# A change to a kernel

A Trainium2 kernel in raw Bass. Each change is traced through the code before it is run; then its result is given, and at the end why.

## The inputs

From the reference program:

~~~python
D_MODEL = 2048
BATCH = 1
SEQ = 256
DEPTH = 1
DEC_BATCH = 8
DEC_SEQ = 8
PAST_LEN = 2048
PAGE_SIZE = 128
MIX = D_MODEL
HEAD_DIM = 64
ATT_WIDTH = MIX // 2
N_HEADS = ATT_WIDTH // HEAD_DIM
SSM_WIDTH = MIX // 4
SSM_GROUP = 16
N_SSM_GROUPS = SSM_WIDTH // SSM_GROUP
SSM_STATE = 64
CONV_CH = MIX // 4
CONV_K = 3
ATT_PATTERNS = ((128, 1), (512, 4), (2048, 16))
ATT_SPAN = 128
ATT_BLOCK = 128
ATT_MAX_WINDOW = 2048
D_FF = -(-8 * D_MODEL // (3 * 256)) * 256
IN_COLS = 3 * ATT_WIDTH + SSM_WIDTH + 3 * CONV_CH
SPLITS = (ATT_WIDTH, 2 * ATT_WIDTH, 3 * ATT_WIDTH, 3 * ATT_WIDTH + SSM_WIDTH,
          3 * ATT_WIDTH + SSM_WIDTH + CONV_CH, 3 * ATT_WIDTH + SSM_WIDTH + 2 * CONV_CH)
DT_MIN = 0.001
DT_MAX = 0.1
RMS_EPS = 1e-6
NEG = -1e30
kernel_name = 'hymba_s5_shortconv_dilated_swa_step'
~~~

The reference program's inputs, by name, type and shape:

~~~text
x_prompt: float32 [1, 256, 2048]
x_sample: float32 [8, 8, 2048]
cache_kv: float32 [1, 8, 2048, 2, 16, 64]
state_conv: float32 [1, 8, 2, 512]
state_ssm_re: float32 [1, 8, 32, 64]
state_ssm_im: float32 [1, 8, 32, 64]
g_mix_norm: float32 [1, 2048]
w_in: float32 [1, 2048, 5120]
ssm_a_re: float32 [1, 32, 64]
ssm_a_im: float32 [1, 32, 64]
ssm_log_dt: float32 [1, 32]
ssm_b_re: float32 [1, 32, 64, 16]
ssm_b_im: float32 [1, 32, 64, 16]
ssm_c_re: float32 [1, 32, 16, 64]
ssm_c_im: float32 [1, 32, 16, 64]
ssm_d: float32 [1, 32, 16]
ssm_w_glu: float32 [1, 512, 512]
ssm_b_glu: float32 [1, 512]
conv_w: float32 [1, 3, 512]
g_out: float32 [1, 2048]
w_out: float32 [1, 2048, 2048]
g_ffn_norm: float32 [1, 2048]
w_gate: float32 [1, 2048, 5632]
w_up: float32 [1, 2048, 5632]
w_down: float32 [1, 5632, 2048]
g_final: float32 [2048]
~~~

## The kernel

This version passes the check below. Parts that the changes do not touch are left out, as marked.

~~~python
import math
from contextlib import ExitStack
import concourse.bass as bass
import numpy as np
from concourse import mybir
ALU = mybir.AluOpType
ACT = mybir.ActivationFunctionType
AX = mybir.AxisListType
F32 = mybir.dt.float32
F32R = mybir.dt.float32r
I32 = mybir.dt.int32
ds = bass.ds
P = 128
D_MODEL, SEQ, DEC_BATCH, DEC_SEQ, PAST_LEN = 2048, 256, 8, 8, 2048
NT = SEQ + DEC_BATCH * DEC_SEQ
KT = D_MODEL // P
N_HEADS, HEAD_DIM = 16, 64
ATT_WIDTH = N_HEADS * HEAD_DIM
SSM_WIDTH = CONV_CH = 512
SSM_GROUP, SSM_STATE = 16, 64
N_GROUPS = SSM_WIDTH // SSM_GROUP
ST = N_GROUPS * SSM_STATE // P
# ... lines 23 to 37 left out
KEY_TILES = (KEYS_OLD + 512) // P
NKEYS = KEY_TILES * P + DEC_BATCH * DEC_SEQ
KU = 2 * P
KN = KEY_TILES * P // KU
TB = 16
KV = 8
UNIT = 1024
RAW, SPL = 4, 2
RAW_FROM, RAW_TO = 24, 96
U_IN, U_DOWN = D_MODEL // 256, D_FF // 256
N_IN = IN_COLS // 512 * U_IN
# ... lines 49 to 52 left out
SLOTS = N_IN + 16
BT_SLOT, VN_SLOT = 18, 56
LATE_SLOTS = (57, 61)
LATE = len(LATE_SLOTS)
# ... lines 57 to 72 left out
def constants():
# ... lines 74 to 78 left out
    first = log_mask(multiplicity(q - np.arange(P)[None, :]))
    second = log_mask(multiplicity(q + P - np.arange(2 * P)[None, :]))
    keep = np.ones((P, SL), np.float32)
    keep[:, 0] = 0
    keep[:, SEQ::STEP1] = 0
    return np.concatenate([np.eye(P, dtype=np.float32), past, new.reshape(P, -1), first, second, keep], axis=1)
# ... lines 85 to 89 left out
V_MIX, V_OUT, V_FFN, V_FIN, V_D, V_GLU, V_CW = 0, 16, 32, 48, 64, 68, 72
V_ARE, V_AIM, V_DT = 84, 100, 116
V_END = 132
def raw_place(u):
    return u % (RAW - 1) if RAW_FROM <= u < RAW_TO else u % RAW
# ... lines 95 to 98 left out
class Steps:
    def __init__(self, eng, sem):
        self.eng, self.sem, self.done, self.it, self.per = eng, sem, 0, None, 0
    def value(self):
        return self.done if self.it is None else self.it * self.per + self.done
    def __call__(self, ins, wait=True):
# ... lines 105 to 109 left out
        self.it, self.per, self.start = it, per, self.done
# ... lines 111 to 113 left out
        self.it = None
def build(nc, a, o):
    with ExitStack() as ctx:
# ... lines 117 to 127 left out
        TILE = NT * 4
# ... lines 129 to 136 left out
        ones = keep.take("ones", [P, P])
# ... lines 138 to 143 left out
        decay = keep.take("decay", [P, ST])
# ... lines 145 to 164 left out
        xh = at("xh", [P, KT, NT], F32R, XN0)
        xl = at("xl", [P, KT, NT], F32R, XN0 + KT * TILE)
# ... lines 167 to 172 left out
        raw = ring.take("raw", [P, RAW, UNIT])
        whi = ring.take("whi", [P, SPL, UNIT], F32R)
        wlo = ring.take("wlo", [P, SPL, UNIT], F32R)
# ... lines 176 to 181 left out
        base1 = powers_place.take("base1", [P, 2, ST, TB])
        base16 = powers_place.take("base16", [P, 2, ST, TB + 1])
# ... lines 184 to 198 left out
        cmat = upper.take("cmat", [P, 2, ST, 32])
        ho = upper.take("ho", [P, 2, ST, STEP1])
# ... lines 201 to 205 left out
        btmp = early.take("btmp", [P, 4, ST, 32])
        hbs = [hb, hb_odd, hb_third, hb_more]
        params = Region(early.end, early.end + 4 * NKEYS)
        par = params.take("par", [P, 15 + 1, ST])
        pari = params.take("pari", [P, ST], I32)
        h0 = params.take("h0", [P, 2, ST, DEC_BATCH])
        ptmp_made = params.take("ptmp_made", [P, 2, SEQ])
        bmat = at("bmat", [P, 2, ST, 32], F32, params.end)
        xadd = at("xadd", [P, 4, NT], F32, END - 8 * TILE)
        hh = at("hh", [P, FT, NT], F32R, H0)
        hl = at("hl", [P, FT, NT], F32R, H0 + FT * TILE)
        hm = at("hm", [P, FT, NT], F32, H0 + FT * TILE)
        hu = at("hu", [P, FT, NT], F32, H0)
        sq = at("sq", [P, KT, NT], F32, H0 + (FT + KT) * TILE)
        ps = ctx.enter_context(nc.psum_tensor("ps", [P, 8, 512], F32))
# ... lines 221 to 227 stand in the diff
        o_scaled o_turned o_moved late_done late_added
        vs_done vs_moved ps_done ps_masked ps_max pp_exp pp_norm ppt_done ppt_moved po_done po_moved
        tab_ready tab_copied dec_ready x_proj x_moved x_rot x_scan ssm_h c_done y_acc state_done y_glu glu_done glu_sig y_gated
        a_hi a_lo a_gain u_turned hb_pair
        conv_taps cu_ready conv_kept conv_done m_ready pool_step dve_step
        h_gate h_ready h_hi h_lo last_bank x_last sq_tile y_gain y_first y_ready""".split()
        names += [f"x_in{i}" for i in range(U_IN)] + [f"x_back{i}" for i in range(4)]
        names += [f"raw_in{i}" for i in range(RAW)] + [f"kv_in{i}" for i in range(KV)]
        S = {n: ctx.enter_context(nc.semaphore(n)) for n in names}
        RAW_IN = [S[f"raw_in{i}"] for i in range(RAW)]
# ... lines 238 to 240 left out
        GEMMS = {"gu": (a["w_gu"], N_IN + N_OUT, D_FF // 512, U_IN, 2),
                 "dn": (a["w_dn"], N_IN + N_OUT + N_GU, 2, U_DOWN, 2 + D_FF // 512)}
        def weight(u):
            if u < N_IN:
                return a["w_in"][8 * BLOCKS[u // 8] + u % 8, :, :]
            u -= N_IN
            if u < 16:
                return a["w_out"][8 * (u % 8 // 2) + (6, 0)[u // 8] + u % 2, :, :]
            return a["w_out"][8 * ((u - 16) // 4) + 2 + u % 4, :, :]
        def kv_place(n):
            return kv[:, n % KV, :] if n % KV < KV - 1 else raw[:, RAW - 1, :]
# ... lines 252 to 255 left out
        Y_DVE = ((4, 1), (5, 1), (6, 2), (8, 2), (10, 2), (12, 2), (14, 2))
# ... lines 257 to 265 left out
        def scan_slot(i, part):
            start = sum(SCAN_TIME[SCAN0:]) * (5 * i + part) // (5 * ST)
            return next(s for s in range(SCAN0, SCAN_END) if sum(SCAN_TIME[SCAN0:s + 1]) > start)
        def scan_parts(s):
            return [(i, part) for i in range(ST) for part in range(5) if scan_slot(i, part) == s]
        def projected(s):
            return [i for i in range(ST) if scan_slot(i - (i < PAIRED and i % 2), 0) == s]
# ... lines 273 to 282 left out
        def fills(s):
            middle, end = [], []
            for i in range(ST):
                if scan_slot(i, 4) + 2 == s and i % 4 == 3:
# ... lines 287 to 323 left out
        KV_ORDER, KV_SLOT = [], []
        for s in range(SLOTS):
            here = [("k", b, i, half) for i in range(KN) for b in batches(s, i) for half in range(2)]
# ... lines 327 to 349 left out
        for s in range(SLOTS):
            for part in fills(s):
                for bank, key in part:
# ... lines 353 to 356 left out
        def _(sy):
            def unit(u):
                if raw_last(u) is not None:
                    sy.wait_ge(S["w_lo"], RAW + raw_last(u) + 1)
                if u >= RAW_TO and raw_place(u) == RAW - 1:
                    sy.wait_ge(S["v_used"], KEY_TILES * DEC_BATCH)
                sy.dma_start(raw[:, raw_place(u), :], weight(u)).then_inc(RAW_IN[raw_place(u)], 16)
            def load_kv(n):
# ... lines 365 to 373 left out
                elif n == KV - 1:
                    sy.wait_ge(S["w_lo"], RAW + RAW_FROM)
                kind, b, i, half = KV_ORDER[n]
                src = a["ck"][KN * b + i, :, ATT_WIDTH * half:ATT_WIDTH * half + ATT_WIDTH] if kind == "k" else a["cv"][KEY_TILES * b + i, :, :]
                sy.dma_start(kv_place(n), src).then_inc(KV_IN[n % KV], 16)
            def load_x(c):
                sy.dma_start(x1[:, 4 * c:4 * c + 4, :], a["xt"][:, 4 * c:4 * c + 4, :]).then_inc(S[f"x_back{c}"], 16)
            def at_slot(s):
# ... lines 382 to 400 left out
                if s == PROMPT0 - 3:
                    sy.wait_ge(S["dec_ready"], ST)
                    sy.wait_ge(S["tab_ready"], ST)
                    sy.dma_start(pmask[:], a["consts"][:, C_PROMPT:C_KEEP]).then_inc(S["pmask_in"], 16)
                if s == PROMPT0 + 3:
                    sy.wait_ge(S["c_done"], ST)
                    sy.wait_ge(S["state_done"], ST)
# ... lines 408 to 421 left out
                if s == SLOTS - 2:
                    sy.wait_ge(S["conv_kept"], 2)
                    sy.dma_start(o["conv"], halo[:]).then_inc(S["conv_stored"], 16)
            sy.dma_start(vec[:], a["vecs"]).then_inc(S["vec_in"], 16)
            sy.dma_start(x1[:, 0, :], a["xt"][:, 0, :]).then_inc(S["x_tile"], 16)
            half = slice(UNIT // 2, UNIT)
            sy.dma_start(raw[:, 0, half], weight(0)[:, half]).then_inc(RAW_IN[0], 16)
# ... lines 429 to 435 stand in the diff
                for u in range(RAW, N_IN + N_OUT):
                    if max(u - (RAW + 2 if u < RAW_FROM else RAW if u <= RAW_TO + RAW - 1 else RAW + 1), 0) == s:
                        unit(u)
                for n in range(len(KV_ORDER)):
                    if (KV0 + n if n < KV else KV_SLOT[n - KV]) == s:
                        load_kv(n)
            def weights(which):
                src, first, pairs, units, _ = GEMMS[which]
                with sy.Fori(0, pairs) as it:
                    for j in range(2 * units):
                        sy.wait_ge(S["w_lo"], it * (2 * units) + (first + j + 1))
                        sy.dma_start(raw[:, j % RAW, :], src[ds(it * (2 * units) + j, 1), :, :].rearrange("a p n -> p (a n)")) \
                            .then_inc(RAW_IN[j % RAW], 16)
            weights("gu")
            weights("dn")
            for name, pieces, n in (("y_ready", Y_DVE, 0), ("y_ready", Y_DVE, 2), ("y_first", Y_POOL, 0), ("y_ready", Y_DVE, 4), ("y_first", Y_POOL, 1),
                                    ("y_ready", Y_DVE, 6)):
                first, tiles = pieces[n]
                sy.wait_ge(S[name], n + 1)
                sy.dma_start(o["y"][:, first:first + tiles, :], yout[:, first:first + tiles, :]).then_inc(S["stored"], 16)
# ... lines 456 to 461 left out
        def _(act):
# ... lines 463 to 469 left out
            def gained_high(first, c, n=4):
                for i in range(n * c, n * c + n):
                    act.activation(xh[:, i, :], x1[:, i, :], ACT.Copy, scale=vec[:, first + i:first + i + 1]).then_inc(S["m_hi"], 1)
            def x_high(j):
                act.wait_ge(S[f"x_in{j}"], 16)
                gained_high(V_MIX, j, 2)
            def high(u):
                act.wait_ge(RAW_IN[raw_place(u)], 16 * raw_count(u))
                act.wait_ge(S["unit_done"], u + 1)
                act.activation(whi[:, u % SPL, :], raw[:, raw_place(u), :], ACT.Copy).then_inc(S["w_hi"], 1)
            def sample_tables(i):
                if i >= 2:
                    act.wait_ge(S["ssm_h"], i - 1)
                for j in range(2):
                    last = act.activation(tab[:, i % 2, j, SEQ:NT].rearrange("p (b s) -> p b s", s=DEC_SEQ),
                                          base1[:, j, i:i + 1, 0:DEC_SEQ].to_broadcast([P, DEC_BATCH, DEC_SEQ]), ACT.Copy)
                last.then_inc(S["tab_copied"], 1)
            def decays(i):
                if i:
                    act.wait_ge(S["x_scan"], i)
                act.activation(dec[:], keep_m[:], ACT.Copy, scale=decay[:, i:i + 1]).then_inc(S["dec_ready"], 1)
            def mixed_high(first, tile):
                for c in range(NC):
                    act.wait_ge(S["m_ready"], (0 if first == ZU else NC) + c + 1)
                    act.activation(xh[:, tile + c, :], z[:, first + c, :], ACT.Copy).then_inc(S["m_hi"], 1)
            def queries(b):
# ... lines 496 to 500 left out
                for e in range(2):
                    h = slice(64 * e, 64 * e + 64)
                    for i in range(2):
                        act.activation(qst[h, b % 2, i:NF:2, 16 * i + 8 * e:16 * i + 8 * e + 8],
                                       z[h, ZQ + i:ZQ + NF:2, SEQ + 8 * b:SEQ + 8 * b + 8], ACT.Copy).then_inc(S["q_ready"], 1)
# ... lines 506 to 508 left out
            def probabilities(b, g):
# ... lines 510 to 514 left out
                act.activation(ptk[:, 4 * g:4 * g + w + new, :].rearrange("p a n -> p (a n)"), ps[:, bank, 0:(w + new) * P], ACT.Copy) \
                    .then_inc(S["pt_moved"], 1 + new)
                if g == 2 and b < LATE:
                    if b == 0:
                        act.wait_ge(S["x_rot"], PAIRED)
                    act.activation(ptk_late[b][:], ps[:, bank, 256:384], ACT.Copy).then_inc(S["pt_moved"], 1)
            def scale_output(b):
# ... lines 522 to 525 left out
                act.activation(osb_late[:, b, :] if b < LATE else osb[:], ps[:, 4, 0:2 * P], ACT.Copy, scale=rsum[:, 1, b:b + 1]).then_inc(S["o_scaled"], 1)
            def move_output(b):
                act.wait_ge(S["o_turned"], TURNS.index(b) + 1)
                bank = 7 if b < LATE else 4
                for e in range(2):
                    for i in range(2):
                        src = ps[64 * e:64 * e + 64, bank, P * i:P * i + P].rearrange("p (c n) -> p c n", n=32)
                        act.activation(z[64 * e:64 * e + 64, ZQ + i:ZQ + NF:2, SEQ + 8 * b:SEQ + 8 * b + 8],
                                       src[:, :, 16 * i + 8 * e:16 * i + 8 * e + 8], ACT.Copy).then_inc(S["o_moved"], 1)
# ... lines 535 to 541 left out
            def prompt_probabilities(r):
                for n, e in enumerate(turn_order(r)):
# ... lines 544 to 546 left out
                    act.activation(ptp[:, e], ps[:, 6 + e, 0:3 * P], ACT.Copy).then_inc(S["ppt_moved"], 1)
            def att_high(i):
                if i == 0:
                    act.wait_ge(S["po_moved"], NF)
                    act.wait_ge(S["v_stored"], 16)
                    act.wait_ge(S["k_stored"], 16)
                gain = V_OUT + 4 + i
                act.activation(ah[:, i, 0:SEQ], z[:, ZQ + i, 0:SEQ], ACT.Copy, scale=vec[:, gain:gain + 1]).then_inc(S["a_hi"], 1)
            half = slice(0, UNIT // 2)
# ... lines 556 to 570 stand in the diff
                    x_high(s + 3)
                if s == GLU0 - 1:
                    act.wait_ge(S["y_acc"], NC)
                    for c in range(NC):
                        act.activation(z[:, ZU + c, :], z[:, ZU + c, :], ACT.Gelu_apprx_tanh).then_inc(S["y_glu"], 1)
                if GLU0 <= s < GLU0 + NC:
# ... lines 577 to 582 left out
                for i in projected(s):
# ... lines 584 to 587 left out
                    act.activation((xs if bank == 6 else xs_odd)[:], ps[:, bank:bank + 2, 0:NT], ACT.Copy).then_inc(S["x_moved"], 1)
                high(s + 2)
                if s == N_IN - 2:
                    act.wait_ge(S["unit_done"], SPL + N_IN - 2)
                    mixed_high(ZU, 8)
                if s == SCAN0 - 1:
                    act.wait_ge(S["early_done"], 1)
# ... lines 595 to 605 stand in the diff
                    act.wait_ge(S["sin_ready"], 2)
                    act.activation(par[:, 14:16, :], par[:, 12:14, :], ACT.Sin).then_inc(S["sin_done"], 1)
                for k, at in enumerate((8, SUM_SSM, SUM_CONV)):
                    if s == at:
                        root(k)
                if s == SUM_SSM - 1:
# ... lines 612 to 633 left out
                for r in prompt_pair(s - 2, 0):
                    act.wait_ge(S["po_done"], r + 1)
                    act.activation(z[:, ZQ + r, 0:SEQ], ps[:, 5, 0:SEQ], ACT.Copy).then_inc(S["po_moved"], 1)
                for r in prompt_pair(s, 1):
                    prompt_probabilities(r)
                    act.wait_ge(S["vs_done"], r + 1)
                    act.activation(vs[:].rearrange("p a n -> p (a n)"), ps[:, 5, 0:2 * P], ACT.Copy).then_inc(S["vs_moved"], 1)
                if s == VN_SLOT:
                    act.wait_ge(S["vn_done"], 1)
                    act.activation(vn[:], ps[:, 7, :], ACT.Copy).then_inc(S["vn_moved"], 1)
# ... lines 644 to 648 left out
                    act.activation(sqa[:, :, SEQ:NT], z[:, ZQ:ZQ + NF, SEQ:NT], ACT.Square).then_inc(S["sq_ready"], 1)
                if s == SAMPLE_SLOT + 1:
                    act.wait_ge(S["a_gain"], 1)
                    act.activation(ah[:, :, SEQ:NT], zg[:], ACT.Copy).then_inc(S["a_hi"], 1)
                for b in batches(s, -1):
# ... lines 654 to 659 stand in the diff
            for u in range(SLOTS + 2, N_IN + N_OUT):
                high(u)
                j = u - SLOTS
                if j == 5:
                    root(3)
# ... lines 665 to 668 left out
            def split(which, it, j):
                _, first, _, units, _ = GEMMS[which]
                act.wait_ge(RAW_IN[j % RAW], it * (16 * 2 * units // RAW) + 16 * raw_count(first + j))
                act.wait_ge(S["unit_done"], it * (2 * units) + (first + j + 1))
                act.activation(whi[:, j % SPL, :], raw[:, j % RAW, :], ACT.Copy).then_inc(S["w_hi"], 1)
# ... lines 674 to 676 left out
            def h_high(it):
                act.wait_ge(S["h_ready"], it + 1)
                act.activation(hh[:, ds(it * 4, 4), :], hm[:, ds(it * 4, 4), :], ACT.Copy).then_inc(S["h_hi"], 1)
# ... lines 680 to 700 left out
            def final_gain(tiles):
                for i in tiles:
                    gain = V_FIN + i
                    act.activation(yout[:, i, :], x1[:, i, :], ACT.Copy, scale=vec[:, gain:gain + 1]).then_inc(S["y_gain"], 1)
# ... lines 705 to 719 left out
            act.activation(rtmp[:, 8:9], ones[:, 0:1], ACT.Sqrt)
# ... lines 721 to 729 left out
            act.wait_ge(S["rstd_spread"], 2)
            act.activation(rstd[:], ps[:, 4, 0:NT], ACT.Copy).then_inc(S["rstd_copied"], 1)
            for n in (1, 3, 5):
                first, tiles = Y_DVE[n]
                act.wait_ge(S["y_ready"], n + 1)
                act.dma_start(o["y"][:, first:first + tiles, :], yout[:, first:first + tiles, :]).then_inc(S["stored"], 16)
        @block.vector
        def _(dve):
            v = nc.vector
            dve.sem_inc(S["w_lo"], RAW)
            v.memset(whi[:, 1, 0:512].bitcast(F32), 1.0).then_inc(S["ones_set"], 1)
            v.memset(ones[:], 1.0).then_inc(S["ones_set"], 1)
# ... lines 742 to 765 left out
            def gained_low(first, before, c, n=4):
                for i in range(n * c, n * c + n):
                    dve.wait_ge(S["m_hi"], before + i + 1)
                    v.scalar_tensor_tensor(out=xl[:, i, :], in0=x1[:, i, :], scalar=vec[:, first + i:first + i + 1],
                                           in1=xh[:, i, :].bitcast(F32), op0=ALU.mult, op1=ALU.subtract).then_inc(S["m_lo"], 1)
            def low(u):
                dve.wait_ge(S["w_hi"], u + 1)
                v.tensor_tensor(wlo[:, u % SPL, :], raw[:, raw_place(u), :], whi[:, u % SPL, :].bitcast(F32), ALU.subtract) \
                    .then_inc(S["w_lo"], 1)
            def evict(u, n):
# ... lines 776 to 778 left out
                else:
                    dve.wait_ge(S["unit_done"], SPL + u + 1)
                bank = first_bank(group) + n
                if u < N_IN:
                    if BLOCKS[group] == 2:
                        dve.wait_ge(S["x_proj"], ST)
                    if BLOCKS[group] == 0:
                        dve.wait_ge(S["c_done"], ST)
# ... lines 787 to 811 left out
            def scan(i, part):
                c_, s_ = (tab[:, i % 2, j:j + 1, :].to_broadcast([P, 2, NT]) for j in range(2))
                if part == 0:
# ... lines 815 to 820 left out
                if part == 1:
                    dve.wait_ge(S["x_rot"], i + 1)
                    step(v.tensor_tensor(tm[:, 0], tm[:, 0], tm[:, 3], ALU.add), wait=False)
                    step(v.tensor_tensor(tm[:, 1], tm[:, 1], tm[:, 2], ALU.subtract))
                    step(v.tensor_tensor(tm[:, 0:2, SEQ:NT:DEC_SEQ], tm[:, 0:2, SEQ:NT:DEC_SEQ], ho[:, :, i, 1:STEP1], ALU.add))
                if part == 2:
# ... lines 827 to 829 left out
                if part == 3:
# ... lines 831 to 833 left out
                if part == 4:
# ... lines 835 to 837 left out
                    step(v.tensor_tensor(h[:, 0], tm[:, 0], tm[:, 3], ALU.subtract), wait=False)
# ... lines 839 to 841 left out
            def input_matrices():
                cf = lambda i: par[:, i, :].rearrange("p (s a) -> p s a", a=1).to_broadcast([P, ST, 32])
                dve.wait_ge(S["b_in"], 16)
                dve.wait_ge(S["cf_ready"], 1)
# ... lines 846 to 849 left out
            def input_sums():
                dve.wait_ge(S["dve_step"], step.value())
                v.tensor_tensor(bmat[:, 0], btmp[:, 0], btmp[:, 1], ALU.subtract).then_inc(S["bt_ready"], 1)
# ... lines 853 to 859 left out
            def prompt_masks(r):
                if r == 0:
                    dve.wait_ge(S["pmask_in"], 16)
                    dve.wait_ge(S["state_done"], ST)
# ... lines 864 to 880 left out
            def normed(first, gain, rstd):
                for c in range(NC):
                    v.scalar_tensor_tensor(out=z[:, first + c, :], in0=z[:, first + c, :], scalar=vec[:, gain + c:gain + c + 1], in1=rstd[:],
                                           op0=ALU.mult, op1=ALU.mult).then_inc(S["m_ready"], 1)
            def mixed_low(first, tile, before):
                for c in range(NC):
                    dve.wait_ge(S["m_hi"], before + c + 1)
                    v.tensor_tensor(xl[:, tile + c, :], z[:, first + c, :], xh[:, tile + c, :].bitcast(F32), ALU.subtract).then_inc(S["m_lo"], 1)
            def att_low(i):
                gain = V_OUT + 4 + i
                dve.wait_ge(S["a_hi"], i + 1)
                v.scalar_tensor_tensor(out=al[:, i, 0:SEQ], in0=z[:, ZQ + i, 0:SEQ], scalar=vec[:, gain:gain + 1],
                                       in1=ah[:, i, 0:SEQ].bitcast(F32), op0=ALU.mult, op1=ALU.subtract).then_inc(S["a_lo"], 1)
            sample = slice(SEQ, NT)
# ... lines 895 to 907 stand in the diff
                    gained_low(V_MIX, 0, s + 3, 2)
                for r in prompt_pair(s, 1):
                    prompt_norms(r)
                if s == N_IN - 1:
                    mixed_low(ZU, 8, KT)
                if is_last(s) and s >= 2 * U_IN - 1:
# ... lines 914 to 921 left out
                for it in range(NC):
                    if scan_slot(4 * it + 3, 4) + 2 == s:
# ... lines 924 to 935 left out
                low(s + 2)
# ... lines 937 to 963 left out
                for n, (at, src) in enumerate(((SUM_SSM - 1, sqs), (SUM_CONV - 1, sqc))):
                    if s == at:
                        dve.wait_ge(S["sq_ready"], 5 + n)
                        step(v.tensor_tensor(src[:, 0:2], src[:, 2:4], src[:, 0:2], ALU.add))
                        v.tensor_tensor(src[:, 0], src[:, 1], src[:, 0], ALU.add).then_inc(S["sq_paired"], 1)
# ... lines 969 to 981 left out
                if s == ATT0 + 5:
                    dve.wait_ge(S["sq_ready"], 8)
                    att_sum(4, slice(0, SEQ))
                if s == ATT0 + 7:
                    att_sum(2, slice(0, SEQ))
                if s == ATT0 + 8:
                    att_sum(1, slice(0, SEQ))
# ... lines 989 to 992 left out
                if s == SAMPLE_SLOT + 2:
                    dve.wait_ge(S["a_hi"], NF + 1)
                    v.tensor_tensor(al[:, :, sample], zg[:], ah[:, :, sample].bitcast(F32), ALU.subtract).then_inc(S["a_lo"], 1)
# ... lines 996 to 1016 left out
                for i, part in scan_parts(s):
                    scan(i, part)
            def scaled_att(c):
                dve.wait_ge(S["unit_done"], SPL + SLOTS + 4 * (c + 1))
# ... lines 1021 to 1027 left out
            for u in range(SLOTS + 2, N_IN + N_OUT):
                j = u - SLOTS
# ... lines 1030 to 1033 left out
                low(u)
# ... lines 1035 to 1039 left out
                if j in (8, 11, 15):
                    gained_low(V_FFN, KT + 2 * NC, (j - 8) // 3)
                if j in (9, 13):
                    scaled_att((j - 5) // 4)
            def split(which, it, j):
                _, first, _, units, _ = GEMMS[which]
                dve.wait_ge(S["w_hi"], it * (2 * units) + (first + j + 1))
                v.tensor_tensor(wlo[:, j % SPL, :], raw[:, j % RAW, :], whi[:, j % SPL, :].bitcast(F32), ALU.subtract) \
                    .then_inc(S["w_lo"], 1)
            def gate_scaled(it):
                dve.wait_ge(S["unit_done"], it * (2 * U_IN) + (SPL + N_IN + N_OUT + U_IN))
                v.tensor_tensor(hm[:, ds(it * 4, 4), :], ps[:, 0:4, 0:NT], rstd4, ALU.mult).then_inc(FREE[0], 1)
            def up_scaled(it):
                dve.wait_ge(S["unit_done"], it * (2 * U_IN) + (SPL + N_IN + N_OUT + 2 * U_IN))
# ... lines 1054 to 1100 left out
            def x_out(it, g):
                dve.wait_ge(S["unit_done"], SPL + N_IN + N_OUT + N_GU + 2 * U_DOWN * it + U_DOWN * (g + 1))
# ... lines 1103 to 1119 left out
            for n in range(4):
                dve.wait_ge(S["last_bank"], n + 1)
                v.tensor_tensor(x1[:, 12 + n, :], ps[:, 4 + n, 0:NT], x1[:, 12 + n, :], ALU.add).then_inc(S["x_last"], 1)
                if 1 <= n < 3:
                    if n == 1:
                        dve.wait_ge(S["sq_added"], 4)
                    if n == 2:
                        dve.wait_ge(S["sq_joined"], 1)
                    dve.wait_ge(S["sq_tile"], n)
                    v.tensor_tensor(sq_last[:, 0, :], sq_last[:, 11 + n, :], sq_last[:, 0, :], ALU.add).then_inc(S["sq_joined"], 1)
# ... lines 1130 to 1137 left out
            v.scalar_tensor_tensor(out=rt, in0=wt, scalar=1.5, in1=rt, op0=ALU.add, op1=ALU.mult).then_inc(S["roots_ready"], 1)
            dve.wait_ge(S["rstd_spread"], 1)
            spread = ps[:, 3, 0:NT].rearrange("p (a n) -> p a n", a=1).to_broadcast([P, 2, NT])
            for first, n in Y_DVE:
                dve.wait_ge(S["y_gain"], first + n)
                v.tensor_tensor(yout[:, first:first + n, :], yout[:, first:first + n, :], spread[:, 0:n], ALU.mult).then_inc(S["y_ready"], 1)
        @block.gpsimd
        def _(pool):
# ... lines 1146 to 1209 left out
            g_.tensor_tensor(arr(10), arr(5), arr(10), ALU.mult).then_inc(S["cf_ready"], 1)
            def powers(c_, s_):
                k = 1
                while k < TB:
# ... lines 1214 to 1219 left out
                    step(g_.tensor_tensor(c_[:, :, k:2 * k], q[0], q[1], ALU.subtract), wait=False)
# ... lines 1221 to 1243 left out
            pool.wait_ge(S["m_lo"], KT)
# ... lines 1245 to 1249 left out
            def table(i):
# ... lines 1251 to 1261 left out
                step(g_.tensor_tensor(cq, cq, q0, ALU.subtract), wait=False)
# ... lines 1263 to 1294 left out
            def add_squares(src, chunks, ready):
# ... lines 1296 to 1299 left out
                g_.tensor_tensor(src[:, 0, :], src[:, 1, :], src[:, 0, :], ALU.add).then_inc(S["sq_added"], 1)
            add_squares(sq_last, 3, 13)
            pool.wait_ge(S["rstd_copied"], 1)
            pool.wait_ge(S["y_gain"], 4)
            for first, n in Y_POOL:
                g_.tensor_tensor(yout[:, first:first + n, :], yout[:, first:first + n, :], rstd4[:, 0:n], ALU.mult).then_inc(S["y_first"], 1)
        @block.tensor
        def _(pe):
            t_ = nc.tensor
            pe.sem_inc(S["unit_done"], SPL)
# ... lines 1310 to 1338 left out
            def scores(b, i):
# ... lines 1340 to 1351 left out
                for half in range(2):
                    pe.wait_ge(KV_IN[(n + half) % KV], 16 * ((n + half) // KV + 1))
                heads(slice(0, KU), lambda f: kv_place(n + f // 4)[:, KU * (f % 4):KU * (f % 4) + KU]).then_inc(S["k_used"], 1)
# ... lines 1355 to 1367 left out
            def weigh(bank, turned, vals, start, stop):
                for c in range(4):
                    last = t_.matmul(ps[32 * c:32 * c + 32, bank, 0:2 * P], turned[:, 32 * c:32 * c + 32], vals[:, 2 * P * c:2 * P * c + 2 * P],
                                     start=start, stop=stop, tile_position=(0, 32 * c))
                return last
            def weigh_new(bank, turned, start, stop):
                for c in range(4):
                    q = slice(64 * (c // 2), 64 * (c // 2) + 64)
                    last = t_.matmul(ps[32 * c:32 * c + 32, bank, 0:2 * P], turned[q, 32 * c:32 * c + 32], vn[q, 2 * P * (c % 2):2 * P * (c % 2) + 2 * P],
# ... lines 1377 to 1388 left out
            def turn_output(b):
                bank, src = (4, osb) if b >= LATE else (7, osb_late[:, b, :])
# ... lines 1391 to 1393 left out
                for i in range(2):
                    last = t_.transpose(ps[:, bank, P * i:P * i + P], src[:, P * i:P * i + P], ident[:])
                last.then_inc(S["o_turned"], 1)
            def prompt_scores(r):
                for rows, keys in ((slice(0, P), slice(0, P)), (slice(P, SEQ), slice(0, SEQ))):
                    for e in range(2):
                        if rows.start == 0:
                            fill(6 + e, "ps", r, e)
                        h = slice(64 * e, 64 * e + 64)
                        last = t_.matmul(ps[:, 6 + e, rows.start:rows.start + keys.stop], z[h, ZQ + r, rows], z[h, ZK + r, keys], start=True, stop=True)
                        if rows.start:
                            last.then_inc(S["ps_done"], 1)
            def prompt_values(r):
                fill(5, "vs", r)
                for i in range(2):
                    last = t_.transpose(ps[:, 5, P * i:P * i + P], z[:, ZV + r, P * i:P * i + P], ident[:])
                last.then_inc(S["vs_done"], 1)
            def turn_prompt(r):
                for e in turn_order(r):
                    pe.wait_ge(S["pp_norm"], 4 * r + 2 * e + 2)
                    fill(6 + e, "ppt", r, e)
                    for i in range(3):
                        last = t_.transpose(ps[:, 6 + e, P * i:P * i + P], sp[:, e, P * i:P * i + P], ident[:])
                    last.then_inc(S["ppt_done"], 1)
            def prompt_output(r):
# ... lines 1419 to 1421 left out
                for k, cols, start, stop in ((0, slice(0, P), True, True), (0, slice(P, SEQ), True, False), (1, slice(P, SEQ), False, True)):
                    for e in range(2):
                        h = slice(64 * e, 64 * e + 64)
                        probs = ptp[:, e, cols.start + P * k:cols.stop + P * k]
                        last = t_.matmul(ps[h, 5, cols], vs[:, k, h], probs, start=start, stop=stop)
                last.then_inc(S["po_done"], 1)
            def glu(n):
# ... lines 1429 to 1431 left out
                for k in range(NC):
                    last = t_.matmul(ps[:, 5, 0:NT], wglu[:, k, P * n:P * n + P], z[:, ZU + k, :], start=(k == 0), stop=(k == NC - 1))
                last.then_inc(S["glu_done"], 1)
            def middle(s):
                for i in range(3, ST, 4):
                    if scan_slot(i, 4) + 2 == s:
# ... lines 1438 to 1447 left out
                if s == SUM_SSM:
                    fill(5, "sum", 1)
                    pe.wait_ge(S["sq_paired"], 1)
                    sums(sqs, [0], 5)
                if s == SUM_CONV:
                    fill(5, "sum", 2)
                    pe.wait_ge(S["sq_paired"], 2)
                    sums(sqc, [0], 5)
            def end(s):
# ... lines 1457 to 1476 left out
                if s == BT_SLOT:
                    pe.wait_ge(S["bt_ready"], 3)
                    pe.wait_ge(S["ident_in"], 16)
                    for i in range(2):
                        fill(6 + i, "bt", i)
                        for c in range(NC):
                            last = t_.transpose(ps[:, 6 + i, P * c:P * c + P], bmat[:, i, 4 * c:4 * c + 4, :].rearrange("p s n -> p (s n)"), ident[:])
                        last.then_inc(S["bt_done"], 1)
                if s == VN_SLOT:
                    pe.wait_ge(S["z_done"], 28)
                    fill(7, "vn", 0)
                    for i in range(4):
                        for e in range(2):
                            last = t_.matmul(ps[64 * e:64 * e + 64, 7, P * i:P * i + P], z[:, ZV + 4 * e + i, SEQ:NT], ident[:], start=True, stop=True,
# ... lines 1491 to 1501 left out
            def inner_unit(u, j, b0):
                pe.wait_ge(S["w_hi"], u + 1)
                for src in (whi, wlo):
                    if src is wlo:
                        pe.wait_ge(S["w_lo"], RAW + u + 1)
                    for n in range(4):
                        for kk in range(2):
                            k = 2 * j + kk
                            if n == 0 and u < U_IN:
                                pe.wait_ge(S["m_lo"], k + 1)
                            w = slice(512 * kk + P * n, 512 * kk + P * n + P)
                            last = t_.matmul(ps[:, b0 + n, 0:NT], src[:, u % SPL, w], xh[:, k, :], start=False, stop=False)
                            if src is whi:
                                t_.matmul(ps[:, b0 + n, 0:NT], whi[:, u % SPL, w], xl[:, k, :], start=False, stop=False)
                        if src is whi and n == 2:
                            middle(u)
                last.then_inc(S["unit_done"], 1)
            def unit(u):
                group, units, j = group_of(u)
                b0 = first_bank(group)
                if 0 < j < units - 1:
# ... lines 1523 to 1529 stand in the diff
                    if j == 0 and group == 2:
                        pe.wait_ge(S["z_done"], n + 1)
                    if j == 0 and 3 <= group <= 10:
                        pe.wait_ge(S["z_done"], 4 * (group - 1) + n + 1)
                    if j == 0 and group > 10:
                        pe.wait_ge(S["x_done"], 4 * (group - 11) + n + 1)
                    for kk in range(2):
                        if u < N_IN:
                            k = 2 * j + kk
                            ready = k + 1
                        else:
                            part = (u - N_IN) // 8
                            k = (8, 0)[part] + 2 * j + kk
# ... lines 1543 to 1554 stand in the diff
                        last.then_inc(S["bank_done"], 1)
                    if n == 1:
                        middle(u)
                end(u)
            pe.wait_ge(S["ones_set"], 2)
# ... lines 1560 to 1579 stand in the diff
                for n in range(4):
                    if n == 3:
                        pe.wait_ge(S["var_ready"], ready)
                    out = ps[:, bank + n, 0:NT]
                    for kk in range(2):
                        w = slice(512 * kk + P * n, 512 * kk + P * n + P)
                        t_.matmul(out, whi[:, u % SPL, w], xs[0][:, kk, :], start=(kk == 0), stop=False)
                        t_.matmul(out, whi[:, u % SPL, w], xs[1][:, kk, :], start=False, stop=False)
                        last = t_.matmul(out, wlo[:, u % SPL, w], xs[0][:, kk, :], start=False, stop=False)
                last.then_inc(S["unit_done"], 1)
            def att_group(c):
                for j in range(4):
                    u = SLOTS + 4 * c + j
# ... lines 1593 to 1595 left out
                    pe.wait_ge(S["w_lo"], RAW + u + 1)
                    for kk in range(2):
                        i = 2 * j + kk
                        for n in range(4):
# ... lines 1600 to 1602 left out
                            w = slice(512 * kk + P * n, 512 * kk + P * n + P)
                            t_.matmul(out, whi[:, u % SPL, w], ah[:, i, :], start=(i == 0), stop=False)
                            t_.matmul(out, whi[:, u % SPL, w], al[:, i, :], start=False, stop=False)
                            last = t_.matmul(out, wlo[:, u % SPL, w], ah[:, i, :], start=False, stop=(i == 2 * NC - 1))
                    last.then_inc(S["unit_done"], 1)
# ... lines 1608 to 1617 left out
            def last_unit(which, ah, al, it, g):
                _, first, _, units, _ = GEMMS[which]
                j = units - 1
                pe.wait_ge(S["w_lo"], it * (2 * units) + (RAW + first + g * units + j + 1))
                slot = (g * units + j) % SPL
                for n in range(4):
                    out = ps[:, 4 * g + n, 0:NT]
                    for kk in range(2):
                        k = 2 * j + kk
                        w = slice(512 * kk + P * n, 512 * kk + P * n + P)
                        t_.matmul(out, whi[:, slot, w], ah[:, k, :], start=False, stop=False)
                        t_.matmul(out, whi[:, slot, w], al[:, k, :], start=False, stop=False)
                        last = t_.matmul(out, wlo[:, slot, w], ah[:, k, :], start=False, stop=(kk == 1))
                    last.then_inc(S["last_bank"], 1)
            def group(which, ah, al, it, g, ready=None, units_less=0, units_done=0, made=None):
                _, first, _, units, before = GEMMS[which]
                pe.wait_ge(FREE[g], it + before)
                for j in range(units_done, units - units_less):
                    pe.wait_ge(S["w_lo"], it * (2 * units) + (RAW + first + g * units + j + 1))
                    slot = (g * units + j) % SPL
                    if made is not None and j % 2 == 0:
                        pe.wait_ge(S["h_lo"], made(j))
                    for kk in range(2):
                        k = 2 * j + kk
                        if ready is not None:
                            pe.wait_ge(S["m_lo"], ready + k + 1)
                        for n in range(4):
                            out = ps[:, 4 * g + n, 0:NT]
                            w = slice(512 * kk + P * n, 512 * kk + P * n + P)
                            t_.matmul(out, whi[:, slot, w], ah[:, k, :], start=(k == 0), stop=False)
                            t_.matmul(out, whi[:, slot, w], al[:, k, :], start=False, stop=False)
                            last = t_.matmul(out, wlo[:, slot, w], ah[:, k, :], start=False, stop=(k == 2 * units - 1))
                    last.then_inc(S["unit_done"], 1)
            group("gu", xh, xl, 0, 0, KT + 2 * NC)
# ... lines 1652 to 1654 left out
            unit_by_bank(N_IN + N_OUT + U_IN, 4, (xh, xl), 5)
            group("gu", xh, xl, 0, 1, units_done=1)
            with pe.Fori(1, D_FF // 512) as it:
                for g in range(2):
                    group("gu", xh, xl, it, g)
# ... lines 1660 to 1662 left out
            group("dn", hh, hl, 1, 1, units_less=1)
            last_unit("dn", hh, hl, 1, 1)
            pe.wait_ge(FREE[0], 2 + D_FF // 512 + 2)
            for n, (i, name, value) in enumerate(((0, "sq_joined", 2), (14, "sq_tile", 3), (15, "sq_tile", 4))):
                pe.wait_ge(S[name], value)
# ... lines 1668 to 1673 stand in the diff
                    last = t_.matmul(ps[:, bank, lo:hi], rstd[:, t:t + 1].to_broadcast([P, P]), ident[:, P - (hi - lo):P], start=True, stop=True)
                last.then_inc(S["rstd_spread"], 1)
def pack_weights(w):
    k, n = w.shape
    return np.ascontiguousarray(w.reshape(k // 256, 2, P, n // 512, 512).transpose(3, 0, 2, 1, 4)).reshape(-1, P, UNIT)
def features(x):
    return x.reshape(x.shape[0], -1, P).transpose(2, 1, 0)
def kernel(x_prompt, x_sample, cache_kv, state_conv, state_ssm_re, state_ssm_im, g_mix_norm, w_in, ssm_a_re, ssm_a_im,
# ... lines 1682 to 1701 left out
    states = lambda x: arr(x).reshape(ST, P).T
# ... lines 1703 to 1706 left out
    ins["state"] = np.stack([arr(x)[0].reshape(DEC_BATCH, ST, P).transpose(2, 1, 0) for x in (state_ssm_re, state_ssm_im)], axis=1)
    def blocks(x):
        x = x.reshape(ST, 2, SSM_STATE, SSM_GROUP)
        out = np.zeros((ST, 2, SSM_STATE, 2, SSM_GROUP), x.dtype)
        out[:, 0, :, 0], out[:, 1, :, 1] = x[:, 0], x[:, 1]
        return out.reshape(ST, P, 32).transpose(1, 0, 2)
# ... lines 1713 to 1716 left out
    outs = {"y": (P, KT, NT), "kv": (P, 2 * NF, NT), "conv": (P, NC, 2 + 2 * DEC_BATCH), "state": (P, 2, ST, STEP1)}
# ... lines 1718 to 1738 left out
~~~

## The check

Each version is built for the chip and then run in the instruction-level simulator with its race detector on. The run must end, and the outputs must be finite and agree with the reference within bounds. A version can fail by a data race, a semaphore race, a deadlock, NaN or inf, wrong values, a read of memory that it has not written, or a refusal by the build. The simulator fills memory that was never written with NaN and refuses most reads of bytes that still belong to an earlier tile.

## Change 1, to the kernel above

~~~diff
--- before.py
+++ after.py
@@ -221,7 +221,7 @@
         names = """vec_in ident_in halo_in b_in mask_in pmask_in c_in h0_in glu_in
         state_stored k_stored v_stored conv_stored stored
         ones_set sq_ready sq_added sq_used pool_sq var_ready root_ready rstd_step rstd_ready m_hi m_lo
-        x_tile half_in warmed hi_first lo_first cf_ready sq_joined sq_paired roots_ready rstd_spread rstd_copied
+        x_tile half_in half_next warmed hi_first lo_first cf_ready sq_joined sq_paired roots_ready rstd_spread rstd_copied
         w_hi w_lo unit_done bank_done z_done x_done free0 free1 x_att
         den_ready den_turned sin_ready sin_done bt_ready bt_done bt_moved c_ready early_done keep_ready
         q_zero q_ready k_used s_masked s_max p_exp s_sum pt_done pt_moved v_used vn_done vn_moved
@@ -429,7 +429,11 @@
             sy.dma_start(x1[:, 1, :], a["xt"][:, 1, :]).then_inc(S["x_in0"], 16)
             for j in range(1, U_IN):
                 sy.dma_start(x1[:, 2 * j:2 * j + 2, :], a["xt"][:, 2 * j:2 * j + 2, :]).then_inc(S[f"x_in{j}"], 16)
-                if j < RAW:
+                if j == 1:
+                    for kk in range(2):
+                        half = slice(512 * kk, 512 * kk + 512)
+                        sy.dma_start(raw[:, 1, half], weight(1)[:, half]).then_inc((S["half_next"], RAW_IN[1])[kk], 16)
+                elif j < RAW:
                     unit(j)
             for s in range(SLOTS + 20):
                 at_slot(s)
@@ -556,15 +560,17 @@
             act.dma_start(raw[:, 0, half], weight(0)[:, half]).then_inc(S["half_in"], 16)
             act.wait_ge(S["vec_in"], 16)
             act.activation(rtmp[:, 0:1], vec[:, 0:1], ACT.Copy)
-            for kk in range(2):
-                half = slice(512 * kk, 512 * kk + 512)
-                act.wait_ge(S[("x_tile", "x_in0")[kk]], 16)
-                gained_high(V_MIX, kk, 1)
-                act.wait_ge((S["half_in"], RAW_IN[0])[kk], 16)
-                act.activation(whi[:, 0, half], raw[:, 0, half], ACT.Copy).then_inc(S[("hi_first", "w_hi")[kk]], 1)
-            x_high(1)
-            act.wait_ge(S["warmed"], 1)
-            high(1)
+            for u in range(2):
+                if u == 1:
+                    x_high(1)
+                    act.wait_ge(S["warmed"], 1)
+                for kk in range(2):
+                    half = slice(512 * kk, 512 * kk + 512)
+                    if u == 0:
+                        act.wait_ge(S[("x_tile", "x_in0")[kk]], 16)
+                        gained_high(V_MIX, kk, 1)
+                    act.wait_ge((S[("half_in", "half_next")[u]], RAW_IN[u])[kk], 16)
+                    act.activation(whi[:, u, half], raw[:, u, half], ACT.Copy).then_inc(S[("hi_first", "w_hi")[kk]], 1)
             x_high(2)
             for s in range(SLOTS):
                 if s + 3 < U_IN:
@@ -595,11 +601,6 @@
                     sample_tables(0)
                     sample_tables(1)
                     decays(0)
-                for i in range(ST):
-                    if i and scan_slot(i - 1, 2) + 1 == s:
-                        decays(i)
-                    if i > 1 and scan_slot(i - 2, 4) + 1 == s:
-                        sample_tables(i)
                 if 1 <= s <= 4:
                     square(0, s - 1)
                 if s == 8:
@@ -654,6 +655,11 @@
                     queries(b)
                 for b in batches(s, 4):
                     exponent(b)
+                for i in range(ST):
+                    if i and scan_slot(i - 1, 2) + 1 == s:
+                        decays(i)
+                    if i > 1 and scan_slot(i - 2, 4) + 1 == s:
+                        sample_tables(i)
             def new_x(c):
                 act.wait_ge(S["x_att"], c + 1)
                 gained_high(V_FFN, c)
@@ -895,13 +901,16 @@
             def att_sum(n, cols):
                 step(v.tensor_tensor(sqa[:, 0:n, cols], sqa[:, n:2 * n, cols], sqa[:, 0:n, cols], ALU.add))
             dve.wait_ge(S["vec_in"], 16)
-            for kk in range(2):
-                half = slice(512 * kk, 512 * kk + 512)
-                gained_low(V_MIX, 0, kk, 1)
-                dve.wait_ge(S[("hi_first", "w_hi")[kk]], 1)
-                v.tensor_tensor(wlo[:, 0, half], raw[:, 0, half], whi[:, 0, half].bitcast(F32), ALU.subtract).then_inc(S[("lo_first", "w_lo")[kk]], 1)
-            gained_low(V_MIX, 0, 1, 2)
-            low(1)
+            for u in range(2):
+                if u == 1:
+                    gained_low(V_MIX, 0, 1, 2)
+                for kk in range(2):
+                    half = slice(512 * kk, 512 * kk + 512)
+                    if u == 0:
+                        gained_low(V_MIX, 0, kk, 1)
+                    dve.wait_ge(S[("hi_first", "w_hi")[kk]], u + 1)
+                    v.tensor_tensor(wlo[:, u, half], raw[:, u, half], whi[:, u, half].bitcast(F32), ALU.subtract) \
+                        .then_inc(S[("lo_first", "w_lo")[kk]], 1)
             gained_low(V_MIX, 0, 2, 2)
             for s in range(SLOTS):
                 if s + 3 < U_IN:
@@ -1523,7 +1532,7 @@
                     inner_unit(u, j, b0)
                     end(u)
                     return
-                pe.wait_ge(S["w_lo"], RAW + u + 1)
+                pe.wait_ge(S["w_hi"], u + 1)
                 for n in range(4):
                     if j == 0 and group == 1 and n == 3:
                         pe.wait_ge(S["var_ready"], 1)
@@ -1543,12 +1552,16 @@
                             ready = KT + NC * part + 2 * j + kk + 1
                         if n == 0 and (u < U_IN or u >= N_IN):
                             pe.wait_ge(S["m_lo"], ready)
-                        first, final = j == 0 and kk == 0, j == units - 1 and kk == 1
+                        first = j == 0 and kk == 0
                         w = slice(512 * kk + P * n, 512 * kk + P * n + P)
                         out = ps[:, b0 + n, 0:NT]
                         t_.matmul(out, whi[:, u % SPL, w], xh[:, k, :], start=first, stop=False)
                         t_.matmul(out, whi[:, u % SPL, w], xl[:, k, :], start=False, stop=False)
-                        last = t_.matmul(out, wlo[:, u % SPL, w], xh[:, k, :], start=False, stop=final)
+                    if n == 0:
+                        pe.wait_ge(S["w_lo"], RAW + u + 1)
+                    for kk in range(2):
+                        w = slice(512 * kk + P * n, 512 * kk + P * n + P)
+                        last = t_.matmul(out, wlo[:, u % SPL, w], xh[:, k - 1 + kk, :], start=False, stop=j == units - 1 and kk == 1)
                     if n == 3:
                         last.then_inc(S["unit_done"], 1)
                     elif j == units - 1:
@@ -1560,20 +1573,22 @@
             for n in (512, 512, 512, 512, 256, 256, 256, 512, 512, 512, 512):
                 last = t_.matmul(ps[:, 7, 0:n], whi[:, 1, 0:P], whi[:, 1, 0:n], start=True, stop=True)
             last.then_inc(S["warmed"], 1)
-            for kk in range(2):
-                for src, part in ((whi, xh), (whi, xl), (wlo, xh)):
-                    if src is wlo:
-                        pe.wait_ge(S[("lo_first", "w_lo")[kk]], (1, RAW + 1)[kk])
-                    elif part is xl:
-                        pe.wait_ge(S["m_lo"], kk + 1)
-                    else:
-                        pe.wait_ge(S["m_hi"], kk + 1)
-                        pe.wait_ge(S[("hi_first", "w_hi")[kk]], 1)
-                    for n in range(4):
-                        w = slice(512 * kk + P * n, 512 * kk + P * n + P)
-                        last = t_.matmul(ps[:, n, 0:NT], src[:, 0, w], part[:, kk, :], start=(kk == 0 and src is whi and part is xh), stop=False)
-            last.then_inc(S["unit_done"], 1)
-            for s in range(1, SLOTS):
+            for u in range(2):
+                for kk in range(2):
+                    k = 2 * u + kk
+                    for src, part in ((whi, xh), (whi, xl), (wlo, xh)):
+                        if src is wlo:
+                            pe.wait_ge(S[("lo_first", "w_lo")[kk]], (u + 1, RAW + u + 1)[kk])
+                        elif part is xl:
+                            pe.wait_ge(S["m_lo"], k + 1)
+                        else:
+                            pe.wait_ge(S["m_hi"], k + 1)
+                            pe.wait_ge(S[("hi_first", "w_hi")[kk]], u + 1)
+                        for n in range(4):
+                            w = slice(512 * kk + P * n, 512 * kk + P * n + P)
+                            last = t_.matmul(ps[:, n, 0:NT], src[:, u, w], part[:, k, :], start=(k == 0 and src is whi and part is xh), stop=False)
+                last.then_inc(S["unit_done"], 1)
+            for s in range(2, SLOTS):
                 unit(s)
             def unit_by_bank(u, bank, xs, ready):
                 pe.wait_ge(S["w_lo"], RAW + u + 1)
@@ -1668,6 +1683,8 @@
                 for t, first in enumerate(TOKENS):
                     last = t_.matmul(ps[:, t, 0:1], sq_last[:, i, first:first + P], ones[:, 0:1], start=(n == 0), stop=(n == 2))
             last.then_inc(S["sq_used"], 1)
+            for i in range(6):
+                t_.matmul(ps[:, 7, 0:P], ones[:], ones[:], start=True, stop=True)
             pe.wait_ge(S["roots_ready"], 1)
             for bank in (3, 4):
                 for t, (lo, hi) in enumerate(((0, P), (P, 2 * P), (2 * P, NT))):
~~~

### Trace

1. The hunks in order.
 - Names: adds semaphore `half_next`.
 - Sync: unit 1 is loaded as two column halves into `raw[:, 1]`, incrementing `half_next` and `RAW_IN[1]`.
 - ACT start: units 0 and 1 are both split by halves, using `hi_first`/`w_hi`.
 - ACT loop: the `decays`/`sample_tables` calls move from before the squares to the end of the slot body.
 - DVE start: unit 1's low part is halved, using `lo_first`/`w_lo`.
 - PE `unit(u)`: first wait becomes `w_hi`; the `wlo` products follow a `w_lo` wait at n = 0.
 - PE start: unit 1 is unrolled beside unit 0, and the loop begins at 2.
 - PE tail: six matmuls of `ones` into bank 7, columns 0 to 127.

2. Names. The printed string holds about 127 words with the new one, and the three list lines add 4+4 for `x_in`/`x_back` groups sized by U_IN (8+4), RAW 4 and KV 8. That totals about 151, below the 256 semaphores the Trainium skill gives a NeuronCore, of which some are reserved.

3. Sync load of unit 1. Does `RAW_IN[1]` still hold the count later waits expect? The kk = 0 half increments `half_next` to 16; kk = 1 increments `RAW_IN[1]` to 16, so unit 1 contributes one 16 as before. Each semaphore has one DMA in flight, so a 16 cannot be filled by another transfer. The bypassed `unit(1)` would have tested `raw_last(1)`; with RAW = 4 slot 1 has no earlier user, and u < RAW_TO. No wait is lost. Each half has source [128, 512] and an equal destination.

4. ACT start. u = 0 is unchanged: `x_tile`, gain tile 0, `half_in`, `hi_first` = 1; then `x_in0`, gain tile 1, `RAW_IN[0]`, `w_hi` = 1. u = 1: `x_high(1)` takes `m_hi` to 4, `warmed` ≥ 1, `half_next` ≥ 16 then `hi_first` = 2, `RAW_IN[1]` ≥ 16 then `w_hi` = 2. The removed `high(1)` also waited `unit_done` ≥ 2. Does anything need that? PE's `sem_inc(S["unit_done"], SPL)` gives 2 at once, so it carried no consumer. The only earlier reader of `whi[:, 1]` is the warm-up burst, closed by `warmed`, which is attached to its last matmul; matmuls complete in program order.

5. DVE start. u = 0 takes `m_hi` ≥ 1, `hi_first` ≥ 1, `lo_first` = 1, `m_hi` ≥ 2, `w_hi` ≥ 1, `w_lo` = RAW+1. u = 1: `gained_low(V_MIX, 0, 1, 2)` needs `m_hi` 3 and 4, then `hi_first` ≥ 2, `lo_first` = 2, `w_hi` ≥ 2, `w_lo` = RAW+2. ACT produces these in the same order, waiting on DVE only through `warmed`, whose `ones_set` DVE raises before its own waits, so there is no cycle. DVE reads of the second half follow `w_hi`, which follows `RAW_IN[1]`; the first follows `half_next` through `hi_first`.

6. PE start. u = 1, kk = 0: k = 2, `m_hi` ≥ 3, `hi_first` ≥ 2, then `m_lo` ≥ 3, then `lo_first` ≥ 2. kk = 1: k = 3, `m_hi` ≥ 4, `w_hi` ≥ 2, `m_lo` ≥ 4, `w_lo` ≥ RAW+2. `start` is true only for k = 0, whi with xh, on banks 0 to 3, so unit 1 accumulates. `unit_done` rises to 3 and then 4, one per u. ACT's `high(2)` waits 3, so `whi[:, 0]` is not overwritten while unit 0 reads it; `low(2)` follows through `w_hi` ≥ 3.

7. What left with `unit(1)`? It was an inner unit (j = 1 of 8), so it called `middle(1)` and `end(1)`. Printed work there is tied to scan completion plus 2, SUM slots, BT_SLOT = 18 and VN_SLOT = 56. Squares on ACT only start at s = 1 and run through s = 4, so a variance sum at PE slot 1 is implausible. Lines 1457 to 1476 are left out.

8. PE `unit(u)`. Is any `wlo` read early? At n = 0 both kk run whi products, then `pe.wait_ge(S["w_lo"], RAW + u + 1)`, then wlo; n = 1 to 3 come later in the queue. The index `k - 1 + kk` after the loop has k at its kk = 1 value: for u = 8, j = 0, k = 1, giving 0 and 1; for u = N_IN, k = 9, giving 8 and 9; for u = 95, part 1, j = 3, k = 7, giving 6 and 7. `start` is at j = 0, kk = 0, `stop` on the final wlo matmul. `xh`/`xl` reads still follow `m_lo` for u < 8 or u ≥ 80.

9. Did the early `w_lo` wait guard PSUM? Bank reuse has explicit waits on `z_done`, `x_done` or `var_ready` at each n before that bank's matmul. `middle` at n = 1 and `end` still come after `w_lo`. Could the delayed wait form a cycle? DVE's `low(u)` is in its slot u-2, ahead of that slot's scans, and PE only waits for it later than before, which adds none.

10. Moved ACT block. Both positions are after `high(s + 2)`. Does DVE need the decay sooner? `decays(i)` runs in slot scan_slot(i-1, 2)+1 and DVE's scan parts stand last in its slot. The moved-past wait in `exponent` concerns DVE work ahead of scans in that slot; some of the others, such as `pt_done` in `probabilities`, are on PE. A cycle needs DVE to need `decays(i)` in a slot before ACT's, meaning part 2 of i and i-1 in one slot. The scans span 16 sets over a time-weighted range bounded by printed slots near 20 to past 50, so successive sets should lie at least a slot apart, though SCAN_TIME is left out.

11. `sample_tables(i)` at scan_slot(i-2, 4)+1 precedes scan(i, 0) by at least a slot. Its own `ssm_h` wait and the `x_scan` wait in `decays` move with it, so `tab` and `dec` stay protected. Sync's `dec_ready` ≥ ST wait at PROMPT0-3 delays what follows it on SP, among it unit s+4 there, needed by ACT in slot s+2 at `high`, which the moved block was already behind. Pool's ordering around `table(i)` is left out.

12. Tail matmuls. Bank 7 was read by DVE at n = 3, `ps[:, 4 + n, 0:NT]`, giving `x_last` = 4. Can the new write meet that read? PE has waited `sq_tile` ≥ 4 for tile 15, whose square needs the new `x1[:, 15, :]`; the ACT lines are left out, but that data order implies the read ended. Later reads use banks 0 to 2 for the sums and 3 and 4 for the spread, never 7. Operands are fp32 [128, 128] in SBUF, output 128 columns, one bank. `ones` was memset at the start and its column is read just before. Bank 7's accumulation ended with `stop=(kk == 1)`.

13. Weighing. No certain fault was found. The riskiest new access is the unit-start read of whi before `w_lo`, closed by `pe.wait_ge(S["w_hi"], u + 1)` with the later `w_lo` wait ahead of every wlo product. The remaining risk is a slot-order deadlock from the moved ACT block through unseen Pool or scan timing. The forecast is a pass.

Verdict before the run: it passes the check (chance of passing: 85 in 100).

### Result

The version passed the check. It also gave the right result on a Trainium2 chip.

## Why change 1 passed

A near version failed with a semaphore race:

~~~text
SemaphoreRace: Activation (I-1347) waits for semaphore $126 half_in >= 16, which can be met by Activation (I-1341) (incremented it to 16) and also by SP (I-132) (incremented it to 32): on hardware the wait may pass after either.
~~~

From that version to this one:

~~~diff
--- before.py
+++ after.py
@@ -222,5 +222,5 @@
         state_stored k_stored v_stored conv_stored stored
         ones_set sq_ready sq_added sq_used pool_sq var_ready root_ready rstd_step rstd_ready m_hi m_lo
-        x_tile half_in warmed hi_first lo_first cf_ready sq_joined sq_paired roots_ready rstd_spread rstd_copied
+        x_tile half_in half_next warmed hi_first lo_first cf_ready sq_joined sq_paired roots_ready rstd_spread rstd_copied
         w_hi w_lo unit_done bank_done z_done x_done free0 free1 x_att
         den_ready den_turned sin_ready sin_done bt_ready bt_done bt_moved c_ready early_done keep_ready
@@ -433,5 +433,5 @@
                     for kk in range(2):
                         half = slice(512 * kk, 512 * kk + 512)
-                        sy.dma_start(raw[:, 1, half], weight(1)[:, half]).then_inc((S["half_in"], RAW_IN[1])[kk], 16)
+                        sy.dma_start(raw[:, 1, half], weight(1)[:, half]).then_inc((S["half_next"], RAW_IN[1])[kk], 16)
                 elif j < RAW:
                     unit(j)
@@ -570,5 +570,5 @@
                         act.wait_ge(S[("x_tile", "x_in0")[kk]], 16)
                         gained_high(V_MIX, kk, 1)
-                    act.wait_ge((S["half_in"], RAW_IN[u])[kk], (16 * u + 16, 16)[kk])
+                    act.wait_ge((S[("half_in", "half_next")[u]], RAW_IN[u])[kk], 16)
                     act.activation(whi[:, u, half], raw[:, u, half], ACT.Copy).then_inc(S[("hi_first", "w_hi")[kk]], 1)
             x_high(2)
~~~

The easiest place to break was the first wait on ACT for unit 0's half, `act.wait_ge((S[("half_in", "half_next")[u]], RAW_IN[u])[kk], 16)`. Two DMAs from different queues can be in flight there: ACT's load of `raw[:, 0, half]` and SP's first half of `raw[:, 1]`. Here the first increments `half_in` and the second `half_next`, so each 16 belongs to one transfer.

The near version gave both to `half_in` and waited for `16 * u + 16`. Its message says that the wait for `half_in >= 16` can be met by Activation (I-1341), to 16, and also by SP (I-132), to 32. Nothing orders the two, so the wait may pass on SP's bytes, or on a mix, while unit 0's half is still landing; the activation into `whi[:, 0, half]` would then read stale weights. Chip harm from that version is not run.

The deciding rule comes from the message, and the Trainium skill's DMA page agrees: a DMA's completion is up to 16 independent increments, so two in flight need one semaphore each where a wait counts only one of them and the other's increments are ordered neither after that wait nor after the counted ones. The second halves are safe likewise: `RAW_IN[0]` and `RAW_IN[1]` each get one 16 here.

The trace in hindsight. The forecast was right. Step 3 decided it, noting "Each semaphore has one DMA in flight".

False: step 2, "about 127 words" and "about 151": the string holds 121, and 8 + 4 + 4 + 8 more give 145, still below the 256 on the core, of which some are reserved. False there too: "the three list lines add 4+4"; the code prints two `names +=` lines, and the `x_in`/`x_back` one adds 8 + 4. Step 8, "for u = 95, part 1, j = 3, k = 7, giving 6 and 7": `weight` takes `u % 2`, two units per group, so j = 1, k = 3, giving 2 and 3.

Steps 7, 10, 11 and 12 rested on left-out lines or guesses: what `middle(1)` and `end(1)` did, the scan slots, Pool's order and the last squares. The pass settles these for the simulator's run; the chip gave the right result.

To carry over. When a load is split into parts or issued from a second queue, check for each waited value that every DMA able to be in flight on that semaphore is one that the value counts, or is ordered after the wait or after the counted increments, since a count short of the full total of two unordered DMAs does not say whose bytes landed.
